# A change to a kernel

A Trainium2 kernel in raw Bass for eight cores. Each change is traced through the code before it is run; then its result is given, and at the end why.

## The inputs

From the reference program:

~~~python
D_MODEL = 1024
BATCH = 8
SEQ = 2048
DEPTH = 1
DEC_BATCH = 128
DEC_SEQ = 8
PAST_LEN = 16384
PAGE_SIZE = 128
CHUNK = 128
SGU_GROUPS = 4
SGU_WIDTH = D_MODEL // 2
SGU_GROUP_DIM = SGU_WIDTH // SGU_GROUPS
POOL_WINDOWS = (2, 4, 8, 16)
POOL_GROUPS = len(POOL_WINDOWS)
POOL_WIDTH = D_MODEL // 4
POOL_GROUP_DIM = POOL_WIDTH // POOL_GROUPS
POOL_STATE = max(POOL_WINDOWS) - 1
N_MEM = 256
X_HEADS = 4
X_WIDTH = D_MODEL // 4
X_HEAD_DIM = X_WIDTH // X_HEADS
N_BRANCH = 3
D_FF = 4 * D_MODEL
D_IN = 2 * SGU_WIDTH + POOL_WIDTH + X_WIDTH + N_BRANCH * D_MODEL
EPS = 1e-6
kernel_name = "hybrid_gmlp_pool_memxattn_decode_step"
def setup_inputs(seed: int = 0) -> dict:
    key = jax.random.key(seed)
    ks = iter(jax.random.split(key, 32))
    nrm = lambda shape, scale=1.0: jax.random.normal(next(ks), shape, jnp.float32) * scale
    gain = lambda shape: 1.0 + 0.05 * jax.random.normal(next(ks), shape, jnp.float32)
    L = DEPTH
    return {
        "x_prompt": nrm((BATCH, SEQ, D_MODEL)),
        "x_sample": nrm((DEC_BATCH, DEC_SEQ, D_MODEL)),
        "mem_prompt": nrm((BATCH, N_MEM, D_MODEL)),
        "cache_mem_k": nrm((L, DEC_BATCH, N_MEM, X_HEADS, X_HEAD_DIM)),
        "cache_mem_v": nrm((L, DEC_BATCH, N_MEM, X_HEADS, X_HEAD_DIM)),
        "state_pool": nrm((L, DEC_BATCH, POOL_STATE, POOL_WIDTH)),
        "g_mix": gain((L, D_MODEL)),
        "w_in": nrm((L, D_MODEL, D_IN), D_MODEL ** -0.5),
        "g_v": gain((L, SGU_WIDTH)),
        "b_v": nrm((L, SGU_WIDTH), 0.02),
        "w_s": nrm((L, SGU_GROUPS, CHUNK, CHUNK), CHUNK ** -0.5),
        "b_s": gain((L, SGU_GROUPS, CHUNK)),
        "w_pool": nrm((L, POOL_GROUPS, POOL_GROUP_DIM, POOL_GROUP_DIM), POOL_GROUP_DIM ** -0.5),
        "pool_scale": 1.0 + 0.1 * nrm((L, POOL_WIDTH)),
        "g_mem": gain((L, D_MODEL)),
        "w_kv": nrm((L, D_MODEL, 2 * X_WIDTH), D_MODEL ** -0.5),
        "w_out_a": nrm((L, SGU_WIDTH, D_MODEL), SGU_WIDTH ** -0.5),
        "w_out_b": nrm((L, POOL_WIDTH, D_MODEL), POOL_WIDTH ** -0.5),
        "w_out_c": nrm((L, X_WIDTH, D_MODEL), X_WIDTH ** -0.5),
        "w_o": nrm((L, D_MODEL, D_MODEL), D_MODEL ** -0.5),
        "g_ffn": gain((L, D_MODEL)),
        "w_up": nrm((L, D_MODEL, D_FF), D_MODEL ** -0.5),
        "w_down": nrm((L, D_FF, D_MODEL), D_FF ** -0.5),
        "g_final": gain((D_MODEL,)),
    }
~~~

## The kernel

This version passes the check below. Parts that the changes do not touch are left out, as marked.

~~~python
import contextlib
import numpy as np
import ml_dtypes
import concourse.bass as bass
import concourse.mybir as mybir
from concourse.bass_utils import run_bass_kernel_spmd
F32 = mybir.dt.float32
BF16 = mybir.dt.bfloat16
AF = mybir.ActivationFunctionType
ALU = mybir.AluOpType
EPS = 1e-6
# ... lines 12 to 18 stand in the diff
        self.nc, self.stack, self.known = nc, stack, known
        self.sems, self.level, self.steps = {}, {}, {}
    def sem(self, kind):
        if kind not in self.sems:
            self.sems[kind] = self.stack.enter_context(self.nc.semaphore(kind))
        return self.sems[kind]
    def up(self, instruction, kind, *key, by=1):
        self.level[kind] = self.level.get(kind, 0) + by
        self.steps[(kind,) + key] = self.level[kind]
        instruction.then_inc(self.sem(kind), by)
    def dma(self, instruction, kind, *key):
        self.up(instruction, kind, *key, by=16)
    def at(self, kind, *key):
        return self.sem(kind), self.known.get((kind,) + key, 1)
def write_program(known):
# ... lines 34 to 36 left out
    def dout(name, shape):
        return nc.dram_tensor(name, list(shape), F32, kind="ExternalOutput").ap()
# ... lines 39 to 42 left out
    spst = din("spst", [16, 15, 256])
# ... lines 44 to 47 left out
    cst = din("cst", [128, C_END])
    cb = din("cb", [128, B_END], BF16)
    gvec = din("gvec", [4, 1024])
    gbv = din("gbv", [1024])
# ... lines 52 to 58 stand in the diff
    with stack, nc.allow_non_contiguous_dma(reason="small strided rows"), \
            nc.allow_low_precision(reason="bf16 matmul operands, fp32 accumulate"):
        marks = Marks(nc, stack, known)
        up, at, dma = marks.up, marks.at, marks.dma
        def sb(name, shape, dt):
            return stack.enter_context(nc.sbuf_tensor(name, list(shape), dt))
        hT = sb("hT", [128, 8, TOK], BF16)
        CR = sb("CR", [128, 8, TOK], BF16)
        CRf = CR[:, :, :].rearrange("p a b -> p (a b)")
        X = sb("X", [128, NT * 1024], F32)
        Xlo = X[:, 0:8192]
        Xhi = X[:, 8192:NT * 1024].bitcast(BF16)
        apre = Xhi[:, 0:4 * TOK].rearrange("p (k c) -> p k c", k=4)
        pm = Xhi[:, 4 * TOK:6 * TOK].rearrange("p (k c) -> p k c", k=2)
# ... lines 73 to 75 left out
        xst = [Xlo[:, i * 1024:(i + 1) * 1024] for i in range(4)]
        xlo16 = Xlo[:, 4096:8192].bitcast(BF16)
        xnA = [xlo16[:, i * 1024:(i + 1) * 1024] for i in range(4)]
        probs2 = xlo16[:, 0:4096].rearrange("p (a c) -> p a c", a=8)
        vh = xlo16[:, 4096:6144].rearrange("p (t c) -> p t c", t=4)
        vhs = xlo16[:, 6144:6656]
        sth = xlo16[:, 6656:7680].rearrange("p (c h x) -> p c h x", c=2, h=2)
# ... lines 83 to 88 stand in the diff
        gm = CRf[:, 6144:8192].bitcast(F32)
        kvs = [CRf[:, 8192 + i * 4096:12288 + i * 4096] for i in range(2)]
        memx = kvs[0].bitcast(F32)
        bvb = kvs[1][:, 1024:2048].bitcast(F32)
        wpf = kvs[1][:, 3072:3584].bitcast(F32)
        qbd = CRf[:, 16384:17408].rearrange("p (f b c) -> p f b c", f=2, b=16)
        zeros = CRf[:, 16384:16896]
        slots = [sb("slot%d" % i, [128, 4096], BF16) for i in range(4)]
        fA = [sb("fA%d" % i, [128, 512], F32) for i in range(7)]
        fW = [sb("fW%d" % i, [128, 512], F32) for i in range(4)]
        fE = sb("fE", [128, 512], F32)
        stats = sb("stats", [128, 300], F32)
        cstt = sb("cstt", [128, C_END], F32)
# ... lines 102 to 110 stand in the diff
        gb = sb("gb", [128, 1024], F32)
        wpbd = sb("wpbd", [128, 2, 128], BF16)
        wpo = [sb("wpo%d" % i, [128, 2, 128], BF16) for i in range(3)]
        kT_p = sb("kT_p", [128, 2, 256], BF16)
        v_p = sb("v_p", [128, 2, 256], BF16)
        nhalf = sb("nhalf", [128, 6], F32)
        tiny = sb("tiny", [1, 8], F32)
        banks = [stack.enter_context(nc.psum_tensor("bank%d" % i, [128, 512], F32)) for i in range(8)]
        wsf = [fW[i][:].rearrange("p (g i) -> p g i", g=4) for i in range(2)]
        hist = fW[2]
        gv_of = {t: fE if t == 16 else fA[t % 4] for t in range(NT)}
        ug_of = [fA[4], fA[5], fA[6], fE]
        gates = fA + fW
        yts = [hT[:, k, 0:2048].bitcast(F32) for k in range(8)]
# ... lines 125 to 143 left out
        def hcols(j):
            return (2048, 2176) if j == 4 else (j * 512, (j + 1) * 512)
        def btiles(j):
            return [16] if j == 4 else [4 * j + i for i in range(4)]
        HT_BY = {t: "hT_act" for t in (0, 1, 2, 6, 8, 9, 10, 11, 16)}
# ... lines 149 to 167 left out
        def W(nm):
            return slots[slot_of[nm]][:, :].rearrange("p (k c) -> p k c", k=8)
# ... lines 170 to 195 left out
        place = {}
        def tensor_program(pe):
            ring = {"n": 0}
            held = [None] * 8
            def take(product, emptied_by):
                i = ring["n"] % 8
                ring["n"] += 1
                if held[i]:
                    pe.wait_ge(*at(*held[i]))
                held[i] = emptied_by
                place[product] = banks[i]
                return banks[i]
            def mm(out, lhsT, rhs, first, last):
                return pe.matmul(out, lhsT=lhsT, rhs=rhs, start=first, stop=last)
            def chain(out, lhs, rhs, kk, k0, k1):
                for k in range(k0, k1):
                    ins = mm(out, lhs(k), rhs(k), k == 0, k == kk - 1)
                return ins
            def gain_row(n):
                b = take(("gain", n), ("gb_row", n))
                up(mm(b[:, :], onef[:], grow[:, n * 512:(n + 1) * 512], True, True), "mm_gain", n)
            def warm(n):
                b = take(("warm",), None)
                for _ in range(n):
                    mm(b[0:64, :], ones, zeros, True, True)
# ... lines 221 to 225 left out
            def T(t):
                b = take(("tr", t), (HT_BY[t], t))
                pe.wait_ge(*at("xn", t))
                up(transposed(b, xnA[t % 4]), "mm_tr", t)
            def V(t, parts=(0, 1)):
# ... lines 231 to 237 stand in the diff
                if 1 in parts and t == 0:
                    pe.wait_ge(*at(*w_mark("v", 1)))
                b = place[("v", t)]
                ins = chain(b[:, :], lambda k: hT[:, k, t * 128:(t + 1) * 128], lambda k: w[:, k, :], 8, 4 * parts[0], 4 * parts[-1] + 4)
                if 1 in parts:
                    up(ins, "mm_v", t)
# ... lines 244 to 265 stand in the diff
                ins = chain(b[:, 0:c1 - c0], lambda k: w[:, k, 256 + ft * 128:256 + (ft + 1) * 128], lambda k: hT[:, k, c0:c1],
                            8, 4 * parts[0], 4 * parts[-1] + 4)
                if 1 in parts:
                    up(ins, "mm_q", j, ft)
            def bc(tab, o, n, g):
                return tab[:, o + g * n:o + (g + 1) * n]
            def WIN(j):
                c0, c1 = hcols(j)
                pe.wait_ge(*at("plo", btiles(j)[-1]))
                if j == 0:
                    pe.wait_ge(*at("d_bnd"))
                if j == 4:
                    pe.wait_ge(*at("sth"))
                    pe.wait_ge(*at("d_bnds"))
                for ft in range(2):
                    b = take(("win", j, ft), ("pm", j, ft))
                    for t in btiles(j):
# ... lines 283 to 304 left out
            def U(j, g, parts=(0, 1)):
                w = W("u")
                c0, c1 = hcols(j)
                if 0 in parts:
                    take(("u", j, g), ("ug", j, g))
                    if j == 0 and g == 0:
                        pe.wait_ge(*at(*w_mark("u", 0)))
                if 1 in parts and j == 0 and g == 0:
                    pe.wait_ge(*at(*w_mark("u", 1)))
                b = place[("u", j, g)]
                ins = chain(b[:, 0:c1 - c0], lambda k: w[:, k, g * 128:(g + 1) * 128], lambda k: hT[:, k, c0:c1], 8, 4 * parts[0], 4 * parts[-1] + 4)
                if 1 in parts:
                    up(ins, "mm_u", j, g)
# ... lines 318 to 324 left out
            def MIX(j, g):
                b = take(("mix", j, g), ("tm", j, g))
                if g == 0:
                    pe.wait_ge(*at("vh", 4 * j + 3))
                    if j == 0:
                        pe.wait_ge(*at("wsT", 0))
                for t in range(4):
                    ins = mm(b[:, t * 128:(t + 1) * 128], vh[:, t, g * 128:(g + 1) * 128], wsT[0][:, g, :], True, True)
                up(ins, "mm_mix", j, g)
# ... lines 334 to 416 left out
            def WPO(m):
                b = take(("wpo", m), ("wpo", m))
                if m == 0:
                    pe.wait_ge(*at("wpbd"))
                pe.wait_ge(*at(*w_mark("mrg%d" % m)))
                for ft in range(2):
                    ins = mm(b[:, ft * 128:(ft + 1) * 128], wpbd[:, ft, :], mrg_out(m, 4 + ft), True, True)
                up(ins, "mm_wpo", m)
            def G(m, si):
                c0, c1 = SPLITS[si]
                for br in range(3):
                    b = take(("g", m, si, br), ("sg", m, si, br))
                    up(chain(b[:, 0:c1 - c0], lambda k: mrg_gate(m, k, br), lambda k: hT[:, k, c0:c1], 8, 0, 8), "mm_g", m, si, br)
            def B(m, si):
                c0, c1 = SPLITS[si]
                if si == 0:
                    pe.wait_ge(*at("wpo", m))
# ... lines 434 to 440 stand in the diff
                            pe.wait_ge(*at("sa_f", 3) if j == 4 else at("o", j, 1))
                    b = take(("b", m, si, br), ("mul", m, si, br))
                    src, lhs, kk = ((apre, lambda k: mrg_out(m, k), 4), (pm, lambda k: wpo[m % 3][:, k, :], 2),
                                    (oT, lambda k: mrg_out(m, 6 + k), 2))[br]
                    up(chain(b[:, 0:c1 - c0], lhs, lambda k: src[:, k, c0:c1], kk, 0, kk), "mm_b", m, si, br)
            def WO(t):
                for n in range(2):
                    w = W("wo%d" % n)
                    b = take(("wo", t, n), ("wo", t, n))
# ... lines 450 to 453 left out
                    up(chain(b[:, :], lambda k: CR[:, k, t * 128:(t + 1) * 128], lambda k: w[:, k, :], 8, 0, 8), "mm_wo", t, n)
            def UPF(g, si, f):
                c0, c1 = SPLITS[si]
                w = W("up%d_%d" % (g, f // 4))
# ... lines 458 to 480 left out
            pe.wait_ge(*at("const", "ones"))
# ... lines 482 to 527 left out
            Q(1, 0)
            Q(1, 1)
            WIN(1)
            U(1, 0)
            T(8)
            U(1, 1)
            MIX(1, 0)
            T(9)
            U(1, 2)
            MIX(1, 1)
            T(10)
# ... lines 539 to 562 stand in the diff
            MIX(2, 1)
# ... lines 564 to 579 stand in the diff
            V(14)
            V(15)
            Q(4, 0)
# ... lines 583 to 589 stand in the diff
            U(3, 1)
            MIX(3, 0)
            U(3, 2)
            MIX(3, 1)
            U(3, 3)
# ... lines 595 to 667 left out
        def scalar_program(act):
            def fn(out, in_, func, **kw):
                return act.activation(out=out, in_=in_, func=func, **kw)
            def square(t):
                act.wait_ge(*at("x%d" % t if 4 <= t < 8 else "x_in%d" % (t % 4), t))
                if t >= 4:
                    act.wait_ge(*at("mm_tr", t - 4))
                up(fn(xnA[t % 4], xst[t % 4], AF.Square, accum_out=s_sq(t)), "sumsq", t)
            def square_mem(i):
# ... lines 677 to 679 left out
                up(fn(kvs[1][:, i * 2048:i * 2048 + 1024], memx[:, i * 1024:(i + 1) * 1024], AF.Square, accum_out=s_sq(17 + i)), "sumsq", 17 + i)
            def T(t):
                b = place[("tr", t)]
                act.wait_ge(*at("mm_tr", t))
                up(fn(hT[:, :, t * 128:(t + 1) * 128], b[:, :].bitcast(BF16).rearrange("p (k c) -> p k c", k=8), AF.Identity), "hT_act", t)
            def V(t):
                act.wait_ge(*at("mm_v", t))
                if t >= 4 and t < 16:
                    act.wait_ge(*at("vh", t - 4))
                if 8 <= t < 16 and t % 4 < 2:
                    act.wait_ge(*at("apre", t // 4 - 1, 2 + t % 4))
                if t == 16:
                    act.wait_ge(*at("o", 1, 1))
# ... lines 693 to 702 stand in the diff
                if j >= 1:
                    act.wait_ge(*at("apre", j - 1, g))
                if j >= 2 and g >= 2:
                    act.wait_ge(*at("o", j - 2, g - 2))
                if j == 3 and g == 3:
                    act.wait_ge(*at("vh", 16))
                up(fn(ug_of[g][:, 0:c1 - c0], place[("u", j, g)][:, 0:c1 - c0], AF.Gelu_apprx_tanh), "ug", j, g)
            def U4():
                act.wait_ge(*at("mm_u4"))
                act.wait_ge(*at("sth"))
                up(fn(fW[2][:], place[("u4",)][:, :], AF.Gelu_apprx_tanh), "ug4")
            def S(j, hp):
                pr = probs_of(j)
                for mc in range(2):
                    for hh in range(2):
# ... lines 718 to 720 left out
                        up(fn(pr[:, hp * 4 + hh * 2 + mc, :], place[("s", j, hp, mc, hh)][:, :], AF.Exp, scale=0.125), "pr", j, hp, mc, hh)
            def AV(j, hp):
                rd = rd_of(j, hp)
                act.wait_ge(*at("mm_bd", j, hp))
                if j == 0:
                    act.wait_ge(*at("apre", 1, 2 + hp))
# ... lines 727 to 733 stand in the diff
                act.wait_ge(*at("rl", j, hp))
                up(fn(rd, rd, AF.Exp, scale=-1.0), "rd", j, hp)
            def K_cast():
                act.wait_ge(*at("kf", 1))
                up(fn(kT_p[:].rearrange("p h m -> p (h m)"), fW[3][:], AF.Identity), "kT")
            def V_cast(t):
                act.wait_ge(*at("vf", t))
                up(fn(v_p[:, t, :], fW[t][:, 0:256], AF.Identity), "vp", t)
            def SA1(g):
# ... lines 743 to 745 left out
                up(fn(samp16(g)[:, 0:256], place[("sa1", g)][:, 0:256], AF.Exp, scale=0.125, accum_out=col(c)), "sa_e", g)
            def G(m, si):
                c0, c1 = SPLITS[si]
                for br in range(3):
                    n = GATE_NO[m, si] + br
                    act.wait_ge(*at("mm_g", m, si, br))
                    if n < 2:
                        act.wait_ge(*at("apre", 3, 2 + n))
# ... lines 754 to 791 left out
            square(7)
            V(4)
            P(4)
            T(6)
# ... lines 796 to 798 left out
            square(8)
            P(6)
            square(9)
            V(7)
            square(10)
            P(7)
            square(11)
            U(1, 0)
            T(8)
            U(1, 1)
            T(9)
# ... lines 810 to 831 stand in the diff
            V(11)
# ... lines 833 to 850 stand in the diff
            V(14)
            V(15)
# ... lines 853 to 855 left out
            for g in range(4):
                U(3, g)
# ... lines 858 to 913 left out
        def vector_program(dve):
            def tt(out, in0, in1, op):
                return dve.tensor_tensor(out=out, in0=in0, in1=in1, op=op)
            def ts(out, in0, s1, s2, op0, op1=None):
                if op1 is None:
                    return dve.tensor_scalar(out=out, in0=in0, scalar1=s1, scalar2=None, op0=op0)
                return dve.tensor_scalar(out=out, in0=in0, scalar1=s1, scalar2=s2, op0=op0, op1=op1)
            def stt(out, in0, scalar, in1, op0, op1):
                return dve.scalar_tensor_tensor(out=out, in0=in0, scalar=scalar, in1=in1, op0=op0, op1=op1)
            def copy(out, in_):
                return dve.tensor_copy(out=out, in_=in_)
# ... lines 925 to 927 left out
            def mean(t, n=1):
                dve.wait_ge(*at("sumsq", t + n - 1))
                up(ts(s_sq(t, n), s_sq(t, n), 1.0 / 1024, EPS, ALU.mult, ALU.add), "meansq", t)
# ... lines 931 to 940 left out
            def T(t):
                dve.wait_ge(*at("mm_tr", t))
                up(copy(hT[:, :, t * 128:(t + 1) * 128], place[("tr", t)][:, :].bitcast(BF16).rearrange("p (k c) -> p k c", k=8)), "hT_dve", t)
            def V(t):
                dve.wait_ge(*at("gv", t))
                up(dve.bn_stats(out=s_bn(t), in_=gv_of[t][:]), "bn", t)
                dve.wait_ge(*at("bn", t))
                up(dve.bn_aggr(out=lnv[:, t, :], in_=s_bn(t)), "bn", t, "aggr")
            def VF(t, n):
                dve.wait_ge(*at("bn", t + n - 1, "aggr"))
                up(ts(lnv[:, t:t + n, 1], lnv[:, t:t + n, 1], EPS, None, ALU.add), "lnv", t)
            def VO(t):
                sc = (lnv[:, t, 0:1], s_lr(t), ALU.subtract, ALU.mult)
# ... lines 954 to 957 left out
                up(ts(vhs if t == 16 else vh[:, t % 4, :], gv_of[t][:], *sc), "vh", t)
                if t >= 15:
                    up(ts(xst[3 if t == 15 else 0][:, 0:512], gv_of[t][:], *sc), "v_out", t)
            def P(t):
                pr = prs if t == 16 else prt[t % 5]
# ... lines 963 to 970 stand in the diff
                dve.wait_ge(*at("mm_q", j, ft))
                if j < 4:
                    ins = copy(oT[:, ft, c0:c1], b[:, 0:c1 - c0])
                else:
                    for hh in range(2):
                        h = 2 * ft + hh
                        ins = copy(qbd[hh * 64:(hh + 1) * 64, ft, :, h * 8:(h + 1) * 8],
                                   b[hh * 64:(hh + 1) * 64, 0:128].rearrange("p (b l) -> p b l", l=8))
                up(ins, "q", j, ft)
            def WIN(j):
                c0, c1 = hcols(j)
                for ft in range(2):
                    dve.wait_ge(*at("mm_win", j, ft))
                    up(copy(pm[:, ft, c0:c1], place[("win", j, ft)][:, 0:c1 - c0]), "pm", j, ft)
            def mask(i):
                dve.wait_ge(*at("d_wst%d" % i))
                if i == 0:
                    dve.wait_ge(*at("d_cst"))
                up(tt(wsf[i], wsf[i], maskT.unsqueeze(1).broadcast_to([128, 4, 128]), ALU.mult), "wsm", i)
# ... lines 990 to 993 left out
            def MIX(j, g):
                dve.wait_ge(*at("mm_mix", j, g))
                if j == 0 and g == 0:
                    dve.wait_ge(*at("cc"))
                if g >= 2:
                    dve.wait_ge(*at("apre", j, g - 2))
                up(stt(tm_of(j, g)[:].rearrange("p (t i) -> p t i", i=128), place[("mix", j, g)][:, :].rearrange("p (t i) -> p t i", i=128),
                       gvcol[:, g:g + 1], CC[:, g:g + 1, :].broadcast_to([128, 4, 128]), ALU.mult, ALU.add), "tm", j, g)
            def MIX4():
                b = place[("mix4",)]
                dve.wait_ge(*at("mm_mix4"))
                dve.wait_ge(*at("d_kv_out", 2))
                for g in range(4):
                    ins = stt(fW[3][:, g * 128:(g + 1) * 128].rearrange("p (b l) -> p b l", l=8), b[:, g * 128:(g + 1) * 128].rearrange("p (b l) -> p b l", l=8),
                              gvcol[:, g:g + 1], CC[:, g:g + 1, 0:8].broadcast_to([128, 16, 8]), ALU.mult, ALU.add)
                up(ins, "tm4")
            def KV():
                dve.wait_ge(*at("apre", 0, 3))
                for hp in range(2):
                    dve.wait_ge(*at("mm_kv", hp))
                    up(copy(fW[3][:, hp * 256:(hp + 1) * 256], place[("k", hp)][:, 0:256]), "kf", hp)
                for t in range(2):
                    dve.wait_ge(*at("mm_kv", 2 + t))
                    if t == 1:
                        dve.wait_ge(*at("wsT", 1))
                    up(copy(fW[t][:, 0:256], place[("vm", t)][:, 0:256]), "vf", t)
# ... lines 1020 to 1026 stand in the diff
                dve.wait_ge(*at("d_hist", 1))
                up(copy(sth[0:120, :, 0, :], h2), "sth_hi")
                dve.wait_ge(*at("sth_hi"))
                up(tt(sth[0:120, :, 1, :], h2, sth[0:120, :, 0, :], ALU.subtract), "sth")
            def AV(j, hp):
                c0, c1 = hcols(j)
                dve.wait_ge(*at("rd", j, hp))
                up(tt(oT[:, hp, c0:c1], place[("bo", j, hp)][:, :], rd_of(j, hp), ALU.mult), "o", j, hp)
            def WPO(m):
                dve.wait_ge(*at("mm_wpo", m))
                up(copy(wpo[m % 3][:].rearrange("p f c -> p (f c)"), place[("wpo", m)][:, 0:256]), "wpo", m)
# ... lines 1038 to 1041 left out
            def SA2(g):
                dve.wait_ge(*at("mm_sa2", g))
                up(copy(samp16(g)[:, 256:512], place[("sa2", g)][:, :].bitcast(BF16)[:, 0:256]), "sa_t", g)
# ... lines 1045 to 1145 left out
            mean(8, 2)
# ... lines 1147 to 1152 left out
            Q(1, 0)
            Q(1, 1)
            mean(10, 2)
# ... lines 1156 to 1158 left out
            WIN(1)
            N(10)
            MIX(1, 0)
            MIX(1, 1)
# ... lines 1163 to 1188 stand in the diff
            Q(2, 1)
# ... lines 1190 to 1210 stand in the diff
            V(14)
            V(15)
            Q(4, 0)
            Q(4, 1)
            P(16)
            V(16)
# ... lines 1217 to 1223 stand in the diff
            WPO(0)
            MIX(3, 2)
            MIX4()
# ... lines 1227 to 1307 left out
        def gpsimd_program(pool):
            def tt(out, in0, in1, op):
                return pool.tensor_tensor(out=out, in0=in0, in1=in1, op=op)
            def load(nm, *after):
                if after:
                    pool.wait_ge(*at(*after))
                dma(pool.dma_start(out=slots[slot_of[nm]][:, :], in_=wpk[CH[nm]]), *w_mark(nm))
            def load_half(nm, a):
                dma(pool.dma_start(out=slots[slot_of[nm]][:, a * 2048:(a + 1) * 2048], in_=wpk[CH[nm]][:, a * 2048:(a + 1) * 2048]), *w_mark(nm, a))
            def load_row(t):
                pool.wait_ge(*at("xn", t - 4))
                dma(pool.dma_start(out=xst[t % 4], in_=xrow(t)), "x%d" % t, t)
            def rstd(t, n=1):
# ... lines 1321 to 1323 left out
                up(tt(s_rs(t, n), s_sq(t, n), nhalf[:, 0:n], ALU.pow), "rstd", t)
            def VF(t, n):
                pool.wait_ge(*at("lnv", t))
                up(tt(s_lr(t, n), lnv[:, t:t + n, 1], nhalf[:, 0:n], ALU.pow), "lnr", t)
# ... lines 1328 to 1333 stand in the diff
                pool.wait_ge(*at("tm", j, g))
                up(tt(apre[:, g, c0:c1], tm_of(j, g)[:], ug_of[g][:], ALU.mult), "apre", j, g)
            def MIX4():
                pool.wait_ge(*at("ug4"))
                pool.wait_ge(*at("tm4"))
                up(tt(apre[:, :, 2048:2176], fW[3][:].rearrange("p (g i) -> p g i", g=4), fW[2][:].rearrange("p (g i) -> p g i", g=4), ALU.mult), "apre4")
            def load_kv(g):
                i = g % 2
                if g == 0:
                    pool.wait_ge(*at("xn", 18))
                elif g == 1:
                    pool.wait_ge(*at("hmT", 1))
                    pool.wait_ge(*at("wpbd"))
                else:
                    pool.wait_ge(*at("mm_sa2b", g - 2))
                dma(pool.dma_start(out=kvs[i][:, 0:2048], in_=ck[g]), "d_k%d" % i, g)
                dma(pool.dma_start(out=kvs[i][:, 2048:4096], in_=cv[g]), "d_v%d" % i, g)
# ... lines 1351 to 1401 left out
            mask(0)
            load("kv")
            MIX(0, 0)
            MIX(0, 1)
            rstd(8, 2)
            MIX(0, 2)
# ... lines 1408 to 1428 stand in the diff
            MIX(3, 0)
            MIX(3, 1)
            load("mrg3", "mm_u", 3, 3)
            MIX(3, 2)
            MIX4()
            MIX(3, 3)
# ... lines 1435 to 1440 stand in the diff
                    load_kv(3)
                if (m, si) == (2, 4):
# ... lines 1443 to 1472 left out
        def sync_program(sp):
            def load_row(t):
                if t >= 4:
                    sp.wait_ge(*at("xn", t - 4))
# ... lines 1477 to 1479 left out
            def TD(t):
                sp.wait_ge(*at("xn", t))
                dma(sp.dma_start_transpose(out=hT[:, :, t * 128:(t + 1) * 128], in_=xnA[t % 4]), "hT_dma%d" % (t % 4), t)
            def TM(i):
                sp.wait_ge(*at("xn", 17 + i))
                dma(sp.dma_start_transpose(out=hmT[:, :, i * 128:(i + 1) * 128], in_=kvs[1][:, i * 2048:i * 2048 + 1024]), "hmT", i)
            def load_X(t):
                dma(sp.dma_start(out=Xt(t), in_=xrow(t)), "X_in%d" % (t % 8), t)
# ... lines 1488 to 1490 left out
            dma(sp.dma_start(out=bnd[:, B_CUR:B_SC], in_=cb[:, B_CUR:B_SC]), "d_bnd")
            dma(sp.dma_start(out=cstt[:], in_=cst), "d_cst")
            sp.wait_ge(*at("x4", 4))
            load_wst(0)
            dma(sp.dma_start(out=bvb, in_=gbv[512:1024].partition_broadcast(128)), "d_bvb")
            dma(sp.dma_start(out=bsb, in_=bsx.partition_broadcast(128)), "d_bsb")
# ... lines 1497 to 1499 left out
            dma(sp.dma_start(out=gm, in_=gvec[1].partition_broadcast(128)), "d_gm")
            for i in range(2):
# ... lines 1502 to 1511 stand in the diff
            TM(0)
            TM(1)
            TD(12)
            sp.wait_ge(*at("kf", 1))
            dma(sp.dma_start(out=mkT, in_=fW[3][:]), "d_kv_out", 0)
            for t in range(2):
                sp.wait_ge(*at("vf", t))
                dma(sp.dma_start(out=mv[t * 128:(t + 1) * 128, :], in_=fW[t][:, 0:256]), "d_kv_out", 1 + t)
# ... lines 1520 to 1531 stand in the diff
            dma(sp.dma_start(out=gb[:], in_=gvec[2].partition_broadcast(128)), "d_gb", "ffn")
            sp.wait_ge(*at("mm_sa3", 3))
            for kind in ("d_cvo0", "d_cvo1", "d_pool_p", "d_pool_s"):
# ... lines 1535 to 1541 left out
            for t in range(NT):
                sp.wait_ge(*at("xg_pool", t))
                sp.wait_ge(*at("xg_dve", t))
                dma(sp.dma_start_transpose(out=hT[:, :, t * 128:(t + 1) * 128], in_=fA[t % 4][:].bitcast(BF16)), "hT_dma%d" % (t % 4), "f", t)
            dma(sp.dma_start(out=gb[:], in_=gvec[3].partition_broadcast(128)), "d_gb", "final")
# ... lines 1547 to 1580 left out
def kernel(x_prompt, x_sample, mem_prompt, cache_mem_k, cache_mem_v, state_pool,
# ... lines 1582 to 1594 left out
    ch = [kv_(w_in[:, 512:1024]), kv_(w_in[:, 1024:1536]), kv_(w_in[:, 0:512]), kv_(w_kv)]
# ... lines 1596 to 1601 left out
    for g in range(4):
        for i in range(2):
            ch.append(kv_(w_up[:, g * 1024 + i * 512:g * 1024 + (i + 1) * 512]))
        for n in range(2):
            ch.append(kv_(w_down[g * 1024:(g + 1) * 1024, n * 512:(n + 1) * 512]))
    wpk = f(np.stack(ch, 0))
    ws, bs, wp = A(w_s)[0], A(b_s)[0], A(w_pool)[0]
    wst = np.zeros((128, 2, 4, 128), np.float32)
# ... lines 1610 to 1612 left out
    wpb = np.zeros((128, 2, 128), np.float32)
    for g in range(4):
        o = (g % 2) * 64
        wpb[o:o + 64, g // 2, o:o + 64] = wp[g].T
    cst = np.zeros((128, C_END), np.float32)
    cst[:, C_MASK:C_MASK + 128] = np.triu(np.ones((128, 128)))
    cst[:, C_GV:C_GV + 4] = A(g_v)[0].reshape(4, 128).T
    cst[:, C_PS:C_PS + 2] = A(pool_scale)[0].reshape(2, 128).T
    tok = np.arange(128)
    d_ = tok[None, :] - tok[:, None]
# ... lines 1623 to 1642 stand in the diff
    shared = {"wpk": wpk, "wst": f(wst.reshape(128, 1024)), "bsx": f(bs.reshape(512)), "wpb": f(wpb.reshape(128, 256)),
              "cst": cst, "cb": cbf, "gvec": f(gvec), "gbv": f(gbv)}
    xp, xs, mem = A(x_prompt), A(x_sample), A(mem_prompt)
    ckk, cvv, sp = A(cache_mem_k)[0], A(cache_mem_v)[0], A(state_pool)[0]
    in_maps = []
    for c in range(8):
        d = dict(shared)
        sl = slice(16 * c, 16 * (c + 1))
        d["x"] = f(np.concatenate([xp[c], xs[sl].reshape(128, 1024)], 0))
        d["mem"] = f(mem[c])
        d["ck"] = f(ckk[sl].reshape(4, 4, 256, 2, 2, 64).transpose(0, 4, 5, 1, 3, 2).reshape(4, 128, 2048))
        d["cv"] = f(cvv[sl].reshape(4, 4, 2, 128, 256).transpose(0, 3, 1, 2, 4).reshape(4, 128, 2048))
        d["spst"] = f(sp[sl])
# ... lines 1656 to 1658 left out
    ya = np.stack([r[c]["y"] for c in range(8)], 0)
    y_prompt = f(ya[:, 0:2048])
    y_sample = f(ya[:, 2048:].reshape(128, 8, 1024))
# ... lines 1662 to 1668 stand in the diff
    return (y_prompt, y_sample, mem_k, mem_v, pool_p, pool_s, cv_p, cv_s)
~~~

## The check

Each version is built for the chip and then run in the instruction-level simulator with its race detector on. The run must end, and the outputs must be finite and agree with the reference within bounds. A version can fail by a data race, a semaphore race, a deadlock, NaN or inf, wrong values, a read of memory that it has not written, or a refusal by the build. The simulator fills memory that was never written with NaN and refuses most reads of bytes that still belong to an earlier tile.

## Change 1, to the kernel above

~~~diff
--- before.py
+++ after.py
@@ -12,7 +12,7 @@
 NT = 17
 TOK = 2176
 SPLITS = [(0, 436), (436, 872), (872, 1308), (1308, 1744), (1744, 2176)]
-C_MASK, C_GV, C_PS, C_END = 0, 128, 132, 134
+C_MASK, C_GV, C_PS, C_IW, C_W, C_END = 0, 128, 132, 134, 136, 138
 B_ID, B_CUR, B_PREV, B_FST, B_SC, B_SS, B_END = 0, 128, 640, 704, 832, 1344, 2368
 class Marks:
     def __init__(self, nc, stack, known):
@@ -52,7 +52,7 @@
     y = dout("y", [TOK, 1024])
     mkT = dout("mkT", [128, 512])
     mv = dout("mv", [256, 256])
-    pool_p = dout("pool_p", [15, 256])
+    pool_pT = dout("pool_pT", [128, 2, 15])
     pool_s = dout("pool_s", [16, 15, 256])
     cvo = dout("cvo", [256, 512])
     stack = contextlib.ExitStack()
@@ -83,6 +83,7 @@
         bsb = xlo16[:, 6144:7168].bitcast(F32)
         prs = xlo16[:, 7680:8192]
         prt = [CRf[:, i * 512:512 + i * 512] for i in range(5)]
+        pch = CRf[:, 0:2112].bitcast(F32).rearrange("p (f c) -> p f c", f=2)
         bnds = CRf[:, 2560:4096]
         probs = CRf[:, 4096:8192].rearrange("p (a c) -> p a c", a=8)
         hmT = CRf[:, 4096:6144].rearrange("p (k c) -> p k c", k=8)
@@ -102,9 +103,15 @@
         maskT = cstt[:, C_MASK:C_MASK + 128]
         gvcol = cstt[:, C_GV:C_GV + 4]
         pscol = cstt[:, C_PS:C_PS + 2]
-        bnd = sb("bnd", [128, B_SC + 64], BF16)
-        ones = bnd[:, B_SC:B_SC + 64]
+        bnd = sb("bnd", [128, B_CUR + 1056 + 64], BF16)
+        ones = bnd[:, B_CUR + 1056:B_CUR + 1120]
         identb = bnd[:, B_ID:B_ID + 128]
+        iwcol = cstt[:, C_IW:C_IW + 2]
+        wcol = cstt[:, C_W:C_W + 2]
+        sumA = bnd[:, B_CUR:B_CUR + 1056].bitcast(F32)
+        sumB_of = {2: CRf[:, 2112:3168].bitcast(F32), 3: Xlo[:, 1024:1552]}
+        pw_of = {(2, 0): fW[2][:], (2, 1): Xlo[:, 1552:2064], (3, 0): Xlo[:, 2064:2576], (3, 1): Xlo[:, 1552:2064]}
+        srow = xst[2][:, 640:896]
         CC = sb("CC", [128, 4, 128], F32)
         jnk = CC[:].rearrange("p g i -> p (g i)").bitcast(BF16)
         onef = sb("onef", [1, 128], F32)
@@ -231,7 +238,7 @@
                 w = W("v")
                 if 0 in parts:
                     b = take(("v", t), ("gv", t))
-                    if t < 8:
+                    if t < 12:
                         pe.wait_ge(*at(HT_BY[t], t))
                     if t == 0:
                         pe.wait_ge(*at(*w_mark("v", 0)))
@@ -244,22 +251,30 @@
             def P(t, parts=(0, 1)):
                 w = W("pq")
                 if 0 in parts:
-                    take(("p", t), ("pout", t) if t >= 15 else ("plo", t))
+                    take(("p", t), ("pout", t) if t == 16 else ("plo", t))
                     if t == 0:
                         pe.wait_ge(*at(*w_mark("pq", 0)))
-                    if 8 <= t < 16:
-                        pe.wait_ge(*at(HT_BY[t], t))
                 if 1 in parts and t == 0:
                     pe.wait_ge(*at(*w_mark("pq", 1)))
                 b = place[("p", t)]
                 ins = chain(b[:, 0:256], lambda k: hT[:, k, t * 128:(t + 1) * 128], lambda k: w[:, k, 0:256], 8, 4 * parts[0], 4 * parts[-1] + 4)
                 if 1 in parts:
                     up(ins, "mm_p", t)
+            def PT(j, ft):
+                w = W("pq")
+                c0, c1 = hcols(j)
+                lhs = lambda k: w[:, k, ft * 128:(ft + 1) * 128]
+                if j == 2:
+                    b = take(("ph", ft), ("phi", "old", ft))
+                    up(chain(b[:, 0:16], lhs, lambda k: hT[:, k, c0 - 16:c0], 8, 0, 8), "mm_p", "old", ft)
+                b = take(("pt", j, ft), ("phi", "ch", j, ft))
+                up(chain(b[:, :], lhs, lambda k: hT[:, k, c0:c1], 8, 0, 8), "mm_p", "ch", j, ft)
             def Q(j, ft, parts=(0, 1)):
                 w = W("pq")
                 c0, c1 = hcols(j)
-                if j == 4 and ft == 0:
-                    pe.wait_ge(*at(HT_BY[16], 16))
+                if j >= 3 and ft == 0:
+                    for t in btiles(j):
+                        pe.wait_ge(*at(HT_BY[t], t))
                 if 0 in parts:
                     take(("q", j, ft), ("q", j, ft))
                 b = place[("q", j, ft)]
@@ -434,7 +449,7 @@
                 if m == 0:
                     j = blocks_in(c0, c1)[-1]
                     pe.wait_ge(*at("apre4") if j == 4 else at("apre", j, 3))
-                    pe.wait_ge(*at("pm", j, 1))
+                    pe.wait_ge(*(at("sums", j, 1, "pm") if j in (2, 3) else at("pm", j, 1)))
                 for br in range(3):
                     if m == 0 and br == 2:
                         for j in blocks_in(c0, c1):
@@ -539,24 +554,21 @@
             U(1, 3)
             MIX(1, 2)
             MIX(1, 3)
-            P(8)
+            V(8)
             T(11)
-            P(9)
-            P(10)
-            P(11)
+            V(9)
+            PT(2, 0)
             U(2, 0)
-            V(8)
-            V(9)
             U(2, 1)
             V(10)
             KV()
             V(11)
             S(0, 0)
-            WIN(2)
             Q(2, 0)
             S(0, 1)
             Q(2, 1)
             AV(0, 0)
+            PT(2, 1)
             AV(0, 1)
             U(2, 2)
             MIX(2, 0)
@@ -564,16 +576,14 @@
             U(2, 3)
             MIX(2, 2)
             MIX(2, 3)
-            P(12)
             S(1, 0)
-            P(13)
-            P(14)
+            Q(3, 0)
             S(1, 1)
-            P(15)
-            Q(3, 0)
             Q(3, 1)
             AV(1, 0)
+            PT(3, 0)
             AV(1, 1)
+            PT(3, 1)
             V(12)
             V(13)
             T(16)
@@ -583,7 +593,6 @@
             Q(4, 1)
             P(16)
             V(16)
-            WIN(3)
             WIN(4)
             U4()
             U(3, 0)
@@ -693,10 +702,21 @@
                 up(fn(gv_of[t][:], place[("v", t)][:, :], AF.Gelu_apprx_tanh), "gv", t)
             def P(t):
                 act.wait_ge(*at("mm_p", t))
-                if 5 <= t < 16:
-                    act.wait_ge(*at("mm_win", (t - 4) // 4, 1))
+                if 5 <= t < 8:
+                    act.wait_ge(*at("mm_win", 0, 1))
                 pr = prs if t == 16 else prt[t % 5]
                 up(fn(pr[:, 0:256], place[("p", t)][:, 0:256], AF.Identity), "phi", t)
+            def PT(j, ft):
+                if j == 2:
+                    act.wait_ge(*at("mm_p", "old", ft))
+                    act.wait_ge(*at("mm_win", 1, 1))
+                    up(fn(pch[:, ft, 0:16], place[("ph", ft)][:, 0:16], AF.Identity), "phi", "old", ft)
+                else:
+                    act.wait_ge(*at("sums", 2, ft, "pm"))
+                    up(fn(pch[:, ft, 0:16], pch[:, ft, 512:528], AF.Identity), "phi", "copy", ft)
+                    act.wait_ge(*at("phi", "copy", ft))
+                act.wait_ge(*at("mm_p", "ch", j, ft))
+                up(fn(pch[:, ft, 16:528], place[("pt", j, ft)][:, :], AF.Identity), "phi", "ch", j, ft)
             def U(j, g):
                 c0, c1 = hcols(j)
                 act.wait_ge(*at("mm_u", j, g))
@@ -727,7 +747,7 @@
                 elif j == 1:
                     act.wait_ge(*at("apre", 2, 2 + hp))
                 elif j == 2:
-                    act.wait_ge(*at(("d_pool_p", "d_pool_s")[hp]))
+                    act.wait_ge(*(at("d_pool_s") if hp else at("sums", 3, 1, "pm")))
                 else:
                     act.wait_ge(*at("o", 2, hp))
                 up(fn(rd, place[("bd", j, hp)][:, :], AF.Ln), "rl", j, hp)
@@ -810,22 +830,19 @@
             U(1, 2)
             T(10)
             U(1, 3)
-            P(8)
-            T(11)
             square_mem(0)
             square_mem(1)
-            P(9)
-            P(10)
-            P(11)
-            U(2, 0)
+            T(11)
+            V(8)
+            V(9)
+            PT(2, 0)
             square(12)
             square(13)
-            V(8)
-            V(9)
+            U(2, 0)
             square(14)
-            square(15)
             U(2, 1)
             V(10)
+            square(15)
             K_cast()
             V_cast(0)
             V_cast(1)
@@ -833,18 +850,17 @@
             S(0, 0)
             S(0, 1)
             AV(0, 0)
+            PT(2, 1)
             AV(0, 1)
             U(2, 2)
             U(2, 3)
-            P(12)
             S(1, 0)
-            P(13)
-            P(14)
             S(1, 1)
             square(16)
-            P(15)
             AV(1, 0)
+            PT(3, 0)
             AV(1, 1)
+            PT(3, 1)
             V(12)
             V(13)
             T(16)
@@ -963,8 +979,17 @@
                 b = place[("p", t)]
                 dve.wait_ge(*at("phi", t))
                 up(tt(pr[:, 256:512], b[:, 0:256], pr[:, 0:256], ALU.subtract), "plo", t)
-                if t >= 15:
-                    up(copy(xst[1 if t == 15 else 2][:, 0:256], b[:, 0:256]), "pout", t)
+                if t == 16:
+                    up(copy(srow, b[:, 0:256]), "pout", t)
+            def PW(j, ft):
+                dve.wait_ge(*at("phi", "ch", j, ft))
+                if (j, ft) == (2, 0):
+                    dve.wait_ge(*at("apre", 0, 2))
+                if (j, ft) == (2, 1):
+                    dve.wait_ge(*at("xn", 14))
+                if (j, ft) == (3, 1):
+                    dve.wait_ge(*at("sums", 2, 1, "pm"))
+                up(ts(pw_of[j, ft], pch[:, ft, 16:528], wcol[:, ft:ft + 1], None, ALU.mult), "plo", "w", j, ft)
             def Q(j, ft):
                 c0, c1 = hcols(j)
                 b = place[("q", j, ft)]
@@ -1020,7 +1045,7 @@
             def pool_weights():
                 dve.wait_ge(*at("d_wpf"))
                 for ft in range(2):
-                    ins = ts(wpbd[:, ft, :], wpf[:, ft * 128:(ft + 1) * 128], pscol[:, ft:ft + 1], None, ALU.mult)
+                    ins = ts(wpbd[:, ft, :], wpf[:, ft * 128:(ft + 1) * 128], pscol[:, ft:ft + 1], iwcol[:, ft:ft + 1], ALU.mult, ALU.mult)
                 up(ins, "wpbd")
             def history():
                 h2 = hist[0:120, :].rearrange("p (c x) -> p c x", c=2)
@@ -1163,26 +1188,22 @@
             N(11)
             MIX(1, 2)
             MIX(1, 3)
-            P(8)
             mean(17, 2)
-            P(9)
-            P(10)
             NM(0)
-            P(11)
             NM(1)
             V(8)
+            V(9)
+            PW(2, 0)
+            mask(1)
             mean(12, 2)
-            mask(1)
-            V(9)
             N(12)
+            V(10)
             mean(14, 2)
-            V(10)
             KV()
             N(13)
             V(11)
             VF(8, 4)
             N(14)
-            WIN(2)
             Q(2, 0)
             for t in range(8, 12):
                 VO(t)
@@ -1190,21 +1211,20 @@
             N(15)
             AV(0, 0)
             AV(0, 1)
+            PW(2, 1)
             MIX(2, 0)
             pool_weights()
             MIX(2, 1)
             MIX(2, 2)
             MIX(2, 3)
-            P(12)
-            P(13)
-            P(14)
-            mean(16)
-            P(15)
             Q(3, 0)
             Q(3, 1)
+            mean(16)
             N(16)
             AV(1, 0)
+            PW(3, 0)
             AV(1, 1)
+            PW(3, 1)
             history()
             V(12)
             V(13)
@@ -1217,7 +1237,6 @@
             VF(12, 5)
             for t in range(12, 17):
                 VO(t)
-            WIN(3)
             WIN(4)
             MIX(3, 0)
             MIX(3, 1)
@@ -1328,6 +1347,29 @@
             def mask(i):
                 pool.wait_ge(*at("wsm", i))
                 up(pool.tensor_copy(out=wsT[i], in_=wsf[i]), "wsT", i)
+            def SUMS(j, ft, steps=(2, 4, 8, 16)):
+                a, b, p, pw = sumA, sumB_of[j], pch[:, ft, :], pw_of[j, ft]
+                c0, c1 = hcols(j)
+                if 2 in steps:
+                    pool.wait_ge(*at("phi", "ch", j, ft))
+                    if (j, ft) == (3, 0):
+                        pool.wait_ge(*at("xn", 13))
+                    up(tt(a[:, 0:526], p[:, 2:528], p[:, 1:527], ALU.add), "sums", j, ft, 2)
+                if ft and 4 in steps:
+                    pool.wait_ge(*at("sums", j, ft, 2))
+                    up(tt(b[:, 0:524], a[:, 2:526], a[:, 0:524], ALU.add), "sums", j, ft, 4)
+                if ft and 8 in steps:
+                    pool.wait_ge(*at("sums", j, ft, 4))
+                    up(tt(a[:, 0:520], b[:, 4:524], b[:, 0:520], ALU.add), "sums", j, ft, 8)
+                if 16 in steps:
+                    o, n = (8, 8) if ft else (14, 2)
+                    pool.wait_ge(*at("sums", j, ft, 8 if ft else 2))
+                    up(tt(b[64:128, 0:512], a[64:128, o:o + 512], a[64:128, o - n:o - n + 512], ALU.add), "sums", j, ft, 16)
+                    pool.wait_ge(*at("sums", j, ft, 16))
+                    pool.wait_ge(*at("plo", "w", j, ft))
+                    tt(pm[0:64, ft, c0:c1], a[0:64, o:o + 512], pw[0:64, :], ALU.subtract)
+                    up(tt(pm[64:128, ft, c0:c1], b[64:128, 0:512], pw[64:128, :], ALU.subtract), "sums", j, ft, "pm")
+                    pool.wait_ge(*at("sums", j, ft, "pm"))
             def MIX(j, g):
                 c0, c1 = hcols(j)
                 pool.wait_ge(*at("ug", j, g))
@@ -1408,21 +1450,28 @@
             MIX(0, 3)
             VF(4, 4)
             rstd(10, 2)
-            for g in range(4):
-                MIX(1, g)
+            MIX(1, 0)
+            MIX(1, 1)
             rstd(17, 2)
+            MIX(1, 2)
+            MIX(1, 3)
+            mask(1)
             rstd(12, 2)
-            mask(1)
+            SUMS(2, 0)
             rstd(14, 2)
             VF(8, 4)
             MIX(2, 0)
             MIX(2, 1)
             load("mrg0", "mm_kv", 3)
+            SUMS(2, 1, (2, 4))
             MIX(2, 2)
             MIX(2, 3)
+            SUMS(2, 1, (8, 16))
             load_kv(0)
             load_kv(1)
             rstd(16)
+            SUMS(3, 0)
+            SUMS(3, 1)
             VF(12, 5)
             load("mrg1", "mm_v", 16)
             load("mrg2", "mm_p", 16)
@@ -1435,6 +1484,7 @@
             pool.wait_ge(*at("d_gb", "v"))
             chunk_out(15)
             chunk_out(16)
+            pool.wait_ge(*at("d_pool_p"))
             for m, si in MERGE:
                 if (m, si) == (1, 2):
                     load_kv(2)
@@ -1502,10 +1552,7 @@
                 dma(sp.dma_start(out=memx[:, i * 1024:(i + 1) * 1024], in_=mem[i * 128:(i + 1) * 128, :]), "d_mem", i)
             load_wst(1)
             dma(sp.dma_start(out=wpf, in_=wpb), "d_wpf")
-            dma(sp.dma_start(out=bnds, in_=cb[:, B_SC:B_END]), "d_bnds")
             sp.wait_ge(*at("apre", 0, 2))
-            for c in range(2):
-                dma(sp.dma_start(out=hist[0:120, c * 256:(c + 1) * 256], in_=spst[c * 8:(c + 1) * 8].rearrange("b r c -> (b r) c")), "d_hist", c)
             dma(sp.dma_start(out=pool_s[:, 0:7, :], in_=spst[:, 8:15, :]), "d_pool_old")
             for t in range(12, 16):
                 load_row(t)
@@ -1520,12 +1567,17 @@
             for t in range(13, 16):
                 TD(t)
             load_row(16)
-            sp.wait_ge(*at("pout", 15))
-            dma(sp.dma_start(out=pool_p, in_=xst[1][113:128, 0:256]), "d_pool_p")
+            sp.wait_ge(*at("sums", 2, 0, "pm"))
+            for c in range(2):
+                dma(sp.dma_start(out=hist[0:120, c * 256:(c + 1) * 256], in_=spst[c * 8:(c + 1) * 8].rearrange("b r c -> (b r) c")), "d_hist", c)
+            sp.wait_ge(*at("sums", 2, 1, "pm"))
+            dma(sp.dma_start(out=bnds, in_=cb[:, B_SC:B_END]), "d_bnds")
+            sp.wait_ge(*at("phi", "ch", 3, 1))
+            dma(sp.dma_start(out=pool_pT, in_=pch[:, :, 513:528]), "d_pool_p")
             sp.wait_ge(*at("xn", 16))
             dma(sp.dma_start(out=gb[:], in_=gbv.partition_broadcast(128)), "d_gb", "v")
             sp.wait_ge(*at("pout", 16))
-            dma(sp.dma_start(out=pool_s[:, 7:15, :], in_=xst[2][:, 0:256]), "d_pool_s")
+            dma(sp.dma_start(out=pool_s[:, 7:15, :], in_=srow), "d_pool_s")
             for o, t in enumerate((15, 16)):
                 sp.wait_ge(*at("v_rows", t))
                 dma(sp.dma_start(out=cvo[o * 128:(o + 1) * 128, :], in_=xst[3 if t == 15 else 0][:, 0:512]), "d_cvo%d" % o)
@@ -1623,20 +1675,23 @@
     cbf = np.zeros((128, B_END), np.float32)
     cbf[:, B_ID:B_ID + 128] = np.eye(128)
     for g, w_ in enumerate((2, 4, 8, 16)):
+        o = (g % 2) * 64
+        cst[o:o + 64, C_IW + g // 2] = 1.0 / w_
+        cst[o:o + 64, C_W + g // 2] = w_
         inw = (d_ >= 0) & (d_ < w_)
-        cbf[:, B_CUR + g * 128:B_CUR + (g + 1) * 128] = inw / w_ - np.eye(128)
+        cbf[:, B_CUR + g * 128:B_CUR + (g + 1) * 128] = inw - w_ * np.eye(128)
         dp = tok[None, 0:16] + 128 - tok[:, None]
-        cbf[:, B_PREV + g * 16:B_PREV + (g + 1) * 16] = (dp < w_) / w_
-        fst = (inw / np.minimum(tok + 1, w_)[None, :] - np.eye(128)).astype(np.float32)[:, 0:16]
+        cbf[:, B_PREV + g * 16:B_PREV + (g + 1) * 16] = dp < w_
+        fst = (w_ * (inw / np.minimum(tok + 1, w_)[None, :] - np.eye(128))).astype(np.float32)[:, 0:16]
         fhi = fst.astype(ml_dtypes.bfloat16).astype(np.float32)
         cbf[:, B_FST + g * 32:B_FST + g * 32 + 16] = fhi
         cbf[:, B_FST + g * 32 + 16:B_FST + g * 32 + 32] = fst - fhi
         same = tok[:, None] // 8 == tok[None, :] // 8
-        cbf[:, B_SC + g * 128:B_SC + (g + 1) * 128] = (inw & same) / w_ - np.eye(128)
+        cbf[:, B_SC + g * 128:B_SC + (g + 1) * 128] = (inw & same) - w_ * np.eye(128)
         r = np.arange(120)
         for c in range(2):
             sb_ = (r[:, None] // 15 + 8 * c == tok[None, :] // 8) & (15 + tok[None, :] % 8 - r[:, None] % 15 < w_)
-            cbf[0:120, B_SS + c * 512 + g * 128:B_SS + c * 512 + (g + 1) * 128] = sb_ / w_
+            cbf[0:120, B_SS + c * 512 + g * 128:B_SS + c * 512 + (g + 1) * 128] = sb_
     cbf = np.ascontiguousarray(cbf.astype(ml_dtypes.bfloat16))
     gvec = np.stack([A(g_mix)[0], A(g_mem)[0], A(g_ffn)[0], A(g_final)], 0)
     gbv = np.concatenate([A(g_v)[0], A(b_v)[0]])
@@ -1662,7 +1717,7 @@
     mk = np.stack([r[c]["mkT"].reshape(2, 64, 2, 256).transpose(3, 2, 0, 1) for c in range(8)], 0)
     mem_k = f(mk.reshape(8, 256, 4, 64)[None])
     mem_v = f(np.stack([r[c]["mv"].reshape(256, 4, 64) for c in range(8)], 0)[None])
-    pool_p = f(np.stack([r[c]["pool_p"] for c in range(8)], 0)[None])
+    pool_p = f(np.stack([r[c]["pool_pT"].transpose(2, 1, 0).reshape(15, 256) for c in range(8)], 0)[None])
     pool_s = f(np.concatenate([r[c]["pool_s"] for c in range(8)], 0)[None])
     cv_p = f(np.stack([r[c]["cvo"][0:128] for c in range(8)], 0)[None])
     cv_s = f(np.concatenate([r[c]["cvo"][128:256].reshape(16, 8, 512) for c in range(8)], 0)[None])
~~~

### Trace

1. The hunks in order:
 - Constants: C_IW and C_W are added, and C_END goes from 134 to 138.
 - Output `pool_p` becomes `pool_pT` [128, 2, 15].
 - `pch` views CRf 0:2112 as fp32 [2, 528], over prt 0 to 4.
 - `bnd` grows from 896 to 1248 columns and `ones` moves to 1184:1248. `sumA` is bnd 128:1184. `sumB_of`, `pw_of` and `srow` use CRf 2112:3168, Xlo 1024:2576, fW[2] and xst[2].
 - PE `V`: the hT wait covers t < 12 instead of t < 8. `P` loses its hT wait for 8 to 15. `PT` is new. `Q` waits on hT for j >= 3.
 - PE `B`: blocks 2 and 3 wait on `sums ... pm`.
 - PE order: P(8..15), WIN(2) and WIN(3) go. V(8) and V(9) move up and PT calls come in.
 - ACT: `P` narrows its wait, `PT` is new, AV(2,0) waits on `sums` 3,1, and the order changes.
 - DVE: `P` writes `srow`, `PW` is new, pool weights take `iwcol`, and the order changes.
 - Pool: `SUMS` is new, and there is a wait on `d_pool_p` before the merge.
 - SP: the bnds and hist loads move later and pool_pT is stored from `pch`.
 - Host: tables are scaled by w, and pool_p is unpacked.

2. Is `sumA` safe over the band tables? `d_bnd` fills bnd 128:832, which WIN(0) and WIN(1) read; WIN(4) has its own `bnds`. The first write of `sumA` is SUMS(2,0), behind `phi ch 2 0`. ACT's PT(2,0) raises that after `act.wait_ge(*at("mm_win", 1, 1))`. Both readers are finished by then. In size, 1056 bf16 columns make 528 fp32, and `ones` lies beyond them.

3. Is `pch` safe over prt? The same `mm_win` 1,1 wait stands before the `old` write for each ft. For j = 3, ACT first waits `sums 2 ft pm`, so Pool has finished the old chunk; PW(2,ft)'s read of it is covered too, because Pool waits `plo w` before raising `pm`. The copy of columns 512:528 into 0:16 is then waited on (`phi copy`) before 16:528 is overwritten. That closes the history carry.

4. Scratch in Xlo. PW(2,1) writes 1552:2064, i.e. xst[1] 528: and xst[2] 0:16, after `xn` 14, so rows 13 and 14 are consumed. PW(3,0) at 2064:2576 follows on the same DVE queue, behind that wait. PW(3,1) reuses the slice after `sums 2 1 pm`. `sumB_of[3]` is guarded by `xn` 13. `srow` is xst[2] 640:896, clear of 2064:2576 (xst[2] 16:528). No overlap is open here.

5. fW[2] and the CRf part. PW(2,0) waits `apre 0 2`, and the hist load now waits `sums 2 0 pm`, so the load cannot overwrite weights still being read. The bnds load at CRf 2560:4096 overlaps sumB_of[2] (2112:3168) and waits `sums 2 1 pm`. Ordered.

6. Arithmetic of SUMS. Step 2 gives a[i] = p[i+2] + p[i+1]; for token c, p[16+c] is current, so a[14+c] is the window of 2 and a[14+c] + a[12+c] is the window of 4. For ft = 1, b[i] spans 4, the new a[i] spans 8, a[8+c] ends at p[16+c], and a[8+c] + a[c] spans 16. The offsets `o, n = (8, 8)` and `(14, 2)` agree. The factor w is undone by `iwcol` in `wpbd`, and the host tables for WIN are scaled by w as well. Values are right if the inputs are.

7. Removed waits: the hT ones. Formerly P(8), P(9), P(10) and P(11) each waited on their hT tile before U(2,0) read all four. Now V waits, and the PE order is U(1,3), MIX(1,2), MIX(1,3), V(8), T(11), V(9), PT(2,0), U(2,0), U(2,1), V(10), KV, V(11). PT(2,0) reads `hT[:, k, c0:c1]` with `hcols(2)` = (1024, 1536), which is tiles 8, 9, 10 and 11. V(8) and V(9) have waited only for 8 and 9. `PT` itself contains no hT wait.

8. Does a ring wait in `take` supply tiles 10 and 11? Each of these products takes one bank. Counting back from `pt 2 0`: ph, V(9), T(11), V(8), MIX(1,3), MIX(1,2), U(1,3), T(10). So `pt` reuses the bank of T(10), held by `("hT_act", 10)`, and tile 10 is covered by that reuse.

 For tile 11: ph reuses MIX(1,1)'s bank (`tm 1 1`, from DVE). V(9) reuses U(1,2)'s (`ug 1 2`). T(11) reuses T(9)'s. V(8) reuses MIX(1,0)'s. None of these comes after ACT's `T(11)`.

9. Where is tile 11 written? `HT_BY` lists 11 under "hT_act", so ACT copies it from PSUM. ACT's order is T(10), U(1,3), square_mem(0), square_mem(1), T(11), V(8), V(9), PT(2,0). T(11) waits `mm_tr` 11, which PE raises just before V(9). The `hT_act` level for 11 is above that for 10, so the wait for 10 does not imply it. PE's first wait for it is the one in V(11), after PT(2,0), U(2,0) and U(2,1).

 Could a wait on an event after T(11) intervene? `gv 8` would be one, but V(8)'s bank is reused four takes after `pt`, beyond PT(2,0) and U(2,0). So the matmuls of PT(2,0) read hT columns 1408:1536 while ACT's write of them is unordered. The engines run their own streams and synchronise only through semaphores, as the Trainium skill's architecture page states. This is a data race between PE reads and an ACT write, and U(2,0) repeats it.

10. Does PT's `old` piece have the same gap? It reads columns 1008:1024, in tile 7, and V(7) has waited on HT_BY[7]. Covered. PT(3,ft) comes after Q(3,0), which now waits for tiles 12 to 15. Covered too.

11. Deadlock check. Pool's SUMS(2,1) needs ACT's PT(2,1), which needs only PE's PT(2,1) and `mm_win`; neither depends on Pool's later MIX(2,2). ACT's PT(3,0) needs `sums 2 0`, already far back in Pool's order. SP reaches the hist load after load_row(16), and DVE's `history` comes after PW(3,1). SP then waits `sums 2 1 pm` and `phi ch 3 1`, neither of which needs a later SP transfer. No cycle shows in the printed lines.

12. Operand legality: SUMS uses SBUF only, so Pool's ban on PSUM is kept. The half-partition adds start at 0 or 64 on both inputs and output alike. The merge's CR writers are left out; the new `d_pool_p` wait guards Pool only.

13. Weighing: the rewritten buffers are guarded, but one hT wait was lost. Tile 11 of hT is read by PT(2,0) before any wait on `hT_act` 11, on every schedule, because no chain of waits connects the two. On some timings the read would also meet memory not yet written, but the missing order is the certain fault, and the race detector should report it first.

Verdict before the run: it fails with a data race (chance of passing: 4 in 100).

### Result

The version failed with a data race.

~~~text
RaceCondition: Single-core race (core 0)
WRITE(hT) without proper synchronization with prior op READ(hT) which is PE instruction #528, but this WRITE is only synchronized with PE instructions through #511.
Prior Instruction I-664 :  PE Matmult out=[dt.float32@bank5_set:[[512, 128], [1, 512]]] in=[dt.bfloat16@hT_set+1024:[[17408, 128], [1, 512]], dt.bfloat16@slot1_set:[[4096, 128], [1, 128]]] start_tensor_calc=True stop_tensor_calc=False tile_size=(128, 128) tile_position=(0, 0) 
Current Instruction I-6220 : ACT Activation out=[dt.bfloat16@hT_set+1408:[[17408, 128], [2176, 8], [1, 128]]] in=[dt.bfloat16@bank2_set:[[1024, 128], [1, 1024]], 0, 1, 0] func=ActivationFunctionType.Identity  update:S[hT_act]++1
~~~

## Trying a fix

Steps 7 to 9 found this fault. PE #528 (I-664, output bank5, hT+1024) is the k = 0 matmul of PT(2, 0); I-6220 is ACT's T(11) at hT+1408 from bank2, ordered only through PE #511. The repair is a PE wait for hT_act 11 before that read.

~~~diff
--- before.py
+++ after.py
@@ -268,4 +268,5 @@
                     b = take(("ph", ft), ("phi", "old", ft))
                     up(chain(b[:, 0:16], lhs, lambda k: hT[:, k, c0 - 16:c0], 8, 0, 8), "mm_p", "old", ft)
+                    pe.wait_ge(*at(HT_BY[btiles(j)[-1]], btiles(j)[-1]))
                 b = take(("pt", j, ft), ("phi", "ch", j, ft))
                 up(chain(b[:, :], lhs, lambda k: hT[:, k, c0:c1], 8, 0, 8), "mm_p", "ch", j, ft)
~~~

Tiles 8 to 11 all raise hT_act in rising order, so a wait for tile 11 covers the whole read of PT(2, 0) and of the later U(2, 0). ACT's T(11) needs only mm_tr 11, raised earlier on PE, and precedes ACT's PT(2, 0), so no cycle should arise. The added risk is small; a race in the reused scratch or in left-out merge lines could still have been hidden by this one. Chance of passing: 77 in 100.

The patched version passed the check.

The run confirms that the reported race is gone; the patched version was not run on a chip. The patch cures the fault. The wait stands directly in front of the first chain that reads tile 11; the "old" chain may still run beside ACT's `T(11)`. The wait is repeated in `PT(2, 1)`, where it adds no order. It could also stand before the call `PT(2, 0)`.

## Why change 1 failed

A PE read of a whole block of hT has to be ordered by waits after the write of every tile in it, since engines synchronise only through semaphores, as the Trainium skill's architecture page states. Before the change PE's `P(8)` to `P(11)` each waited for their own tile under `if 8 <= t < 16`, in front of `U(2, 0)`. On a chip the unordered matmul could read columns 1408:1536 before ACT has written them.

The trace in hindsight. The verdict before the run was right. Steps 7 to 9 decided it: the removed hT waits, the tile range of `PT(2, 0)`, the ring count that covers tile 10 only, and ACT's `T(11)` as the unordered writer. False in step 9: "PE's first wait for it is the one in V(11)". The takes after `pt` are u 2 0, u 2 1, v 10 and then KV's; if KV, whose body is left out, takes one bank for each of its four products, its second take gets T(11)'s bank and waits on `("hT_act", 11)` before `V(11)`, though still after `PT(2, 0)`, `U(2, 0)` and `U(2, 1)`. The conclusion stands. The first result settles the race; the pass of the patched version finds no fault in the rewritten buffers, pool sums or wait order, for the simulator only.

To carry over. When products that each waited for one tile are replaced by one that reads a whole block, check that the new reader, at its new place in the engine's order, is ordered by waits after the write of every tile of the block; one wait may cover several tiles.
